# A change to a kernel

A Trainium2 kernel in raw Bass. Each change is traced through the code before it is run; then its result is given, and at the end why.

## The inputs

From the reference program:

~~~python
D_MODEL = 1024
BATCH = 1
SEQ = 256
DEPTH = 2
GRID_W = 64
CTX_LEN = 256
Q_BLOCK = 128
ROPE_BASE = 10000.0
EPS = 1e-6
MLA_HEADS = 8
MLA_NOPE = 64
MLA_ROPE = 32
MLA_QK = MLA_NOPE + MLA_ROPE
MLA_V = 64
MLA_Q_RANK = 384
MLA_KV_RANK = 256
GQA_HEADS = 8
GQA_KV_HEADS = 2
GQA_GROUP = GQA_HEADS // GQA_KV_HEADS
GQA_DIM = 64
FOUR_GROUPS = 4
FOUR_GROUP_DIM = 128
FOUR_WIDTH = FOUR_GROUPS * FOUR_GROUP_DIM
D_FF = 2816
CONV_W = 3
N_BRANCH = 3
KV_COLS = MLA_KV_RANK + MLA_ROPE + 2 * GQA_KV_HEADS * GQA_DIM
Q_COLS = MLA_Q_RANK + GQA_HEADS * GQA_DIM
FOUR_START = KV_COLS + Q_COLS
GATE_START = FOUR_START + FOUR_WIDTH
IN_COLS = GATE_START + N_BRANCH * D_MODEL
A_HEADS = 8
A_HEAD_DIM = 64
A_WIDTH = A_HEADS * A_HEAD_DIM
DILATED_PATTERNS = ((128, 1), (512, 4), (2048, 16))
A_HALF_STEPS = 64
A_BLOCK = 64
REL_BUCKETS = 32
REL_MAX_DISTANCE = 1024
B_HEADS = 4
B_KEY_DIM = 128
B_VAL_DIM = 256
B_K_WIDTH = B_HEADS * B_KEY_DIM
B_V_WIDTH = B_HEADS * B_VAL_DIM
CHUNK = 32
def setup_inputs(seed=0):
    out = dict(first_inputs(seed))
    for name, value in second_inputs(seed + 1).items():
        if name != "x":
            out[name + "_2"] = value
    return out
def setup_inputs(seed=0):
    import zlib
    import numpy as np
    out = dict(_drawn_inputs(seed))
    spreads = {}
    factors = {'ctx': 2.968,
     'b_mod': 3.808,
     'g_norm1': 8.0,
     'g_norm2': 6.056,
     'g_cq': 8.0,
     'g_ckv': 8.0,
     'g_qn_mla': 8.0,
     'g_kn_mla': 8.0,
     'g_qn_gqa': 8.0,
     'g_kn_gqa': 8.0,
     'conv_b': 8.0,
     'gla_gate_up_2': 2.674,
     'gla_gate_bias_2': 7.741,
     'gla_norm_2': 28.764,
     'hgrn_lower_bounds_2': 8.0,
     'hgrn_norm_2': 25.542,
     'rel_bias_2': 8.0}
    for name, (base, spread) in spreads.items():
        noise = np.random.default_rng([zlib.crc32(name.encode()), seed]).standard_normal(out[name].shape)
        drawn = base * np.exp(spread * noise) if base else spread * noise
        out[name] = __import__('jax').numpy.asarray(drawn.astype(out[name].dtype))
    for name, factor in factors.items():
        out[name] = (out[name] * factor).astype(out[name].dtype)
    return out
~~~

## The kernel

This version passes the check below. Parts that the changes do not touch are left out, as marked.

~~~python
from contextlib import ExitStack
import concourse.bass as bass
import numpy as np
from concourse import mybir
F32 = mybir.dt.float32
F32R = mybir.dt.float32r
U32 = mybir.dt.uint32
ALU = mybir.AluOpType
ACT = mybir.ActivationFunctionType
AX = mybir.AxisListType
P = 128
D = 1024
KD = D // P
SEQ = 256
DEPTH = 2
EPS = 1e-6
LN_EPS = 1e-5
HEADS = 8
NOPE, ROPE, MLA_QK, MLA_V = 64, 32, 96, 64
Q_RANK, KV_RANK = 384, 256
GQA_KV, GQA_DIM = 2, 64
# ... lines 22 to 29 stand in the diff
KF = D_FF // P
MOD = 6 * D
MOD_TILES = MOD // P
# ... lines 33 to 44 left out
GROUP = 2
C_GROUPS = C_HEADS // GROUP
CHUNK = 32
CHUNKS = SEQ // CHUNK
DEEPNORM_ALPHA = (2 * DEPTH) ** 0.25
DIFFS = 2 * SEQ - 1
BUCKETS = 32
MASKED = -1e30
RING = 2
PAIRS = 2
MERGE_ROWS = 18
SLOT = MERGE_ROWS * P
COLS = 256
CHUNK8 = KD * COLS
WIDE = 512
WIDE_ROWS = CHUNK8 // WIDE
DOWN_ROWS = (4, 4, 4, 4, 3, 3)
AFTER_DOWN = tuple(WIDE * k for k in DOWN_ROWS[1:] + (WIDE_ROWS,))
OUT_PARTS = 3
GEMM_BANKS = 4
SHEET_ROWS = [109, 88, 109, 88, 52, DEPTH * MOD_TILES, 2 * KD]
# ... lines 66 to 69 left out
FIRST_MOD = 2 * D // COLS
# ... lines 71 to 83 left out
        self.turn, self.made, self.reads = 0, 0, [0] * GEMM_BANKS
# ... lines 85 to 90 left out
    def event(self):
        self.made += 1
        return self.made_now()
    def made_now(self):
        return self.made if self.loop is None else self.loop[0] * self.loop[1] + self.made
    def reads_now(self, b, back=0):
        n = self.reads[b] - back
        return n if self.loop is None or not self.loop[2][b] else self.loop[0] * self.loop[2][b] + n
# ... lines 99 to 104 left out
        _, events, per, made, reads = self.loop
        assert self.made - made == events and [a - b for a, b in zip(self.reads, reads)] == per
        self.made = made + times * events
        self.reads = [r + times * p for r, p in zip(reads, per)]
# ... lines 109 to 111 left out
        self.sem, self.n, self.loop = sem, 0, None
    def next(self, by=1):
        self.n += by
        return self.now()
# ... lines 116 to 121 left out
        _, per, n = self.loop
# ... lines 123 to 127 left out
    def next(self, loads=1):
        s = self.n % RING
        self.n += 1
        return s, self.landed[s].next(16 * loads)
# ... lines 132 to 140 left out
def items_of(layer):
    return 4 if layer < DEPTH - 1 else 2
GQA_HEADS_OF = {"k": GQA_KV, "q": HEADS}
# ... lines 144 to 151 stand in the diff
    return t, at if at < HEADS else HEADS + at % 2 * (HEADS // GQA_KV) + (at - HEADS) // 2
def prep_tiles(layer):
# ... lines 154 to 156 left out
def two_block_kernel(nc, a, out):
    ctx = ExitStack()
    with ctx:
        def sb(name, shape, dt=F32):
            return ctx.enter_context(nc.sbuf_tensor(name, shape, dt))
        def sem(name):
            return ctx.enter_context(nc.semaphore(name))
        pb = [ctx.enter_context(nc.psum_tensor(f"bank{i}", [P, 512], F32)) for i in range(8)]
        x_tok = sb("x_tok", [P, 4, D])
# ... lines 166 to 169 left out
        cols = sb("cols", [P, len(SHEET_ROWS), max(SHEET_ROWS)])
        g_rows = sb("g_rows", [P, DEPTH, 320])
        sil_c = sb("sil_c", [P, KD, 2])
        mod_t = sb("mod_t", [P, DEPTH, MOD_TILES, 2])
        mod_gain = sb("mod_gain", [P, DEPTH, 2, KD, 2])
        eps = sb("eps", [P, 4])
        small = sb("small", [P, 96])
# ... lines 177 to 179 left out
        SIZES = (RING * SLOT, 2 * PAIRS * SLOT, 2 * KD * 512, 24576)
        RAW, SPLIT, ACTS, X = (sum(SIZES[:i]) for i in range(4))
# ... lines 182 to 193 left out
        def view(at, *shape):
            return shaped(rows(P, at, int(np.prod(shape))), shape)
# ... lines 196 to 202 left out
        w_co, w_fi = parts("weights", SPLIT, PAIRS, SLOT)
        hT = parts("normed", ACTS, KD, 512)
# ... lines 205 to 217 stand in the diff
        diff_sb = rows(HEADS, X + 21136, DIFFS)
        kT = view(SPLIT, 9, 512)
# ... lines 220 to 228 left out
        proj = view(X + 8192, 4, AT_GATE)
# ... lines 230 to 260 left out
        totals, spans = [[view(X + 13312 + (2 * e + d) * 2 * GROUP * CHUNKS, 2, GROUP * CHUNKS) for d in range(2)]
                         for e in range(2)]
# ... lines 263 to 279 left out
        gate_dram = nc.dram_tensor("gate_rows", [2 * DEPTH, 2 * KD, P], F32, kind="Internal").ap()
        diff_dram = nc.dram_tensor("bias_by_distance", [HEADS, DIFFS], F32, kind="Internal").ap()
# ... lines 282 to 288 stand in the diff
        dve_done, act_done = sem("dve_done"), sem("act_done")
        banks_cleared = sem("banks_cleared")
        silu_ready, diff_ready, diff_saved = sem("silu_ready"), sem("diff_ready"), sem("diff_saved")
        mid_ready, mid_coarse = sem("mid_ready"), sem("mid_coarse")
        mod_ready, gates_saved, gates_loaded = sem("mod_ready"), sem("gates_saved"), sem("gates_loaded")
        x_done = sem("x_done")
        gains_ready, tables_ready, gqa_ready = sem("gains_ready"), sem("tables_ready"), sem("gqa_ready")
        roots_ready, xn_ready = sem("roots_ready"), sem("xn_ready")
        h_coarse, h_ready, act_coarse = sem("h_coarse"), sem("h_ready"), sem("act_coarse")
        h_half, h_even, odd_ready = sem("h_half"), sem("h_even"), sem("odd_ready")
        ukv_loaded, uq_loaded, dft_loaded = sem("ukv_loaded"), sem("uq_loaded"), sem("dft_loaded")
        raw_ready, sq_ready, ssh_ready = sem("raw_ready"), sem("sq_ready"), sem("ssh_ready")
# ... lines 301 to 314 left out
        def kview(w):
            return w.rearrange("(k p) n -> p k n", p=P)
# ... lines 317 to 324 left out
        def _(pe):
# ... lines 326 to 331 left out
            def weights(loads=1):
                s, v = ring.next(loads)
                pe.wait_ge(landed[s], v)
                return raw_w[:, s, :]
            def release():
                slot_release.append(("mm", u.made))
            def split_weights(k, n, loads=1):
                ring.next(loads)
                p = fine.n % PAIRS
                pe.wait_ge(fine_ready, fine.next())
                slot_release.append(("fine", fine.n))
                return [w[:, p, 0:k * n].rearrange("p (k n) -> p k n", k=k) for w in (w_co, w_fi)]
# ... lines 344 to 348 left out
            def end(mm):
                mm.then_inc(gemm_done, 1)
                u.event()
# ... lines 352 to 355 left out
            def seen_next(s, by=1):
                pe.wait_ge(s, seen[s].next(by))
# ... lines 358 to 369 left out
            def transposes(ins, parts_in=P, width=P):
                ps = begin()
                for j, blk in enumerate(ins):
                    w = blk.shape[1]
                    mm = nc.tensor.transpose(ps[0:w, j * width:j * width + parts_in], blk, ident[0:parts_in, 0:parts_in])
                end(mm)
# ... lines 376 to 386 left out
            def token_rows(o, acts, a0, t, w, k_rows, n, first, last):
                for k in range(k_rows):
                    mm = three(o, [v[:, a0 + k, t * P:(t + 1) * P] for v in acts], [v[:, k, 0:n] for v in w],
                               first and k == 0, last and k == k_rows - 1)
                return mm
# ... lines 392 to 401 stand in the diff
                        if part == 1 and j == 0 and last_row:
                            token_rows(accs[j][:, 0:m], acts, WIDE_ROWS, t, w, WIDE_ROWS - 1, m, False, False)
# ... lines 404 to 412 left out
            def latent_product(acts, t, w, k_rows, n, c0):
# ... lines 414 to 417 left out
                end(mm)
            def first_product(i):
# ... lines 420 to 439 stand in the diff
                transposes([first_rows[:, m * P:(m + 1) * P] for m in range(4 * pair, 4 * pair + 4)], parts_in=MOD_ROWS)
            def keep_busy(n):
                for _ in range(n):
                    nc.tensor.matmul(pb[7][:, 0:P], ident[:, :], ident[:, :], start=True, stop=True)
            def xn_transposes(t):
# ... lines 445 to 451 stand in the diff
                pe.wait_ge(bank_read[b], n)
                transposes(pieces, parts_in=MOD_ROWS)
            mod_open = []
            def mod_half(early=False):
# ... lines 456 to 470 left out
                release()
                if half == 1 and early:
# ... lines 473 to 486 stand in the diff
                        token_product(hT, t - 1, w, COLS)
                if project:
# ... lines 489 to 499 stand in the diff
                for l in range(DEPTH):
                    ps = begin()
                    for j, (kind, which) in enumerate(GAIN_AT):
# ... lines 503 to 509 stand in the diff
                    seen_next(xn_ready)
# ... lines 511 to 740 left out
            pe.wait_ge(banks_cleared, GEMM_BANKS)
# ... lines 742 to 764 stand in the diff
                keep_busy(6)
# ... lines 766 to 961 left out
        def _(act):
# ... lines 963 to 973 left out
            def take():
                b = u.bank()
                act.wait_ge(gemm_done, u.event())
                return b, pb[b]
            def skip(n=1):
                for _ in range(n):
                    u.bank()
                    u.event()
            def read(ins, b):
                ins.then_inc(bank_read[b], 1)
            def step(ins):
                ins.then_inc(act_done, 1)
                done.next()
            def settle():
                act.wait_ge(act_done, done.now())
# ... lines 989 to 992 left out
            def seen_next(s, by=1):
                act.wait_ge(s, seen[s].next(by))
            def copy_out(dst, m=P, n=512):
                b, ps = take()
                read(nc.scalar.copy(dst, ps[0:m, 0:n]), b)
            def split(size, loads=1, ahead=0):
                s, v = ring.next(loads)
                act.wait_ge(landed[s], v)
                act.wait_ge(gemm_done, u.made_now() + ahead)
                p = coarse.n % PAIRS
                nc.scalar.copy(w_co[:, p, 0:size], raw_w[:, s, 0:size]).then_inc(coarse_ready, 1)
                coarse.next()
# ... lines 1005 to 1026 left out
                mod_halves[0] += 1
            def sqrt_table():
# ... lines 1029 to 1035 stand in the diff
            def row_root(t, updates):
                act.wait_ge(x_done, updates + t + 1)
# ... lines 1038 to 1040 left out
            def norm(l, second, nt, updates):
# ... lines 1042 to 1045 left out
                act.wait_ge(mod_ready, 1 + (l or second) + (l and second))
                before = seen[h_ready].n
                for t in range(nt):
# ... lines 1049 to 1053 left out
                    for k in range(4):
                        m = nc.scalar.activation(affine[:, t % 2, k, :], ps[:, k * P:(k + 1) * P], ACT.Identity,
                                                 scale=mod_gain[:, l, second, k, t // 2:t // 2 + 1],
                                                 bias=mod_t[:, l, 3 * KD * second + k, t // 2:t // 2 + 1])
# ... lines 1058 to 1060 left out
                    act.wait_ge(bank_read[b], u.reads_now(b))
                    settle()
# ... lines 1063 to 1076 stand in the diff
                        if t >= 1:
                            copy_out(proj[:, t - 1, 0:COLS], n=COLS)
                if not second:
                    copy_out(proj[:, nt - 1, 0:COLS], n=COLS)
                if second:
                    seen[h_even].next()
# ... lines 1083 to 1109 stand in the diff
                    if t < full:
                        at = 4 * KV_RANK + t * Q_RANK
                        step(nc.scalar.activation(lat_squares[:, at:at + Q_RANK], proj[:, t, AT_CQ:AT_CQ + Q_RANK], ACT.Square,
                                                  accum_out=small[:, 20 + t:21 + t]))
                settle()
                nc.scalar.activation(small[:, 24:28], small[:, 16:20], ACT.Sqrt, scale=1.0 / KV_RANK,
                                     bias=eps[:, 0:1]).then_inc(roots_ready, 1)
                nc.scalar.activation(small[:, 28:28 + full], small[:, 20:20 + full], ACT.Sqrt, scale=1.0 / Q_RANK,
                                     bias=eps[:, 0:1]).then_inc(roots_ready, 1)
# ... lines 1119 to 1191 left out
                    def copy(dst, src):
                        if t < ROPED_TILES:
                            return nc.scalar.copy(dst, src)
                        gain = 4 + int(kind == "k")
                        return nc.scalar.activation(dst, src, ACT.Identity, scale=gain_cols[:, l, gain:gain + 1])
# ... lines 1197 to 1365 left out
            act.wait_ge(x_loaded, 16)
            squares_of_x(range(2))
            settle()
# ... lines 1369 to 1382 stand in the diff
                heads_prep(l)
                attend(l)
# ... lines 1385 to 1599 left out
        def _(dve):
# ... lines 1601 to 1607 left out
            def take():
                b = u.bank()
                dve.wait_ge(gemm_done, u.event())
                return b, pb[b]
            def skip(n=1):
                for _ in range(n):
                    u.bank()
                    u.event()
            def read(ins, b):
                ins.then_inc(bank_read[b], 1)
            def step(ins):
                ins.then_inc(dve_done, 1)
                done.next()
            def settle():
                dve.wait_ge(dve_done, done.now())
            def link(ins):
                step(ins)
                settle()
# ... lines 1626 to 1629 left out
            def seen_next(s, by=1):
                dve.wait_ge(s, seen[s].next(by))
            def copy_out(dst, m=P, n=512):
                b, ps = take()
                read(nc.vector.tensor_copy(dst, ps[0:m, 0:n]), b)
# ... lines 1635 to 1657 left out
            def later():
                b = u.bank()
                return b, u.event(), u.reads_now(b)
# ... lines 1661 to 1663 left out
            def mod_out(unit, l, c, n):
                b, ps = made(unit)
                at = slice(2 * c, 2 * (c + n))
                bias = cols[:, 5, l * MOD_TILES + 2 * c:l * MOD_TILES + 2 * (c + n)]
                bias = bias.rearrange("p (m s) -> p m s", s=1).to_broadcast([P, 2 * n, 2])
                strips = ps[:, 0:2 * n * P].rearrange("p (m j r) -> p m r j", m=2 * n, j=MOD_STRIPS)[:, :, 0:2, :]
                link(nc.vector.tensor_reduce(mod_t[:, l, at, :], strips, AX.X, ALU.add))
                read(nc.vector.tensor_tensor(mod_t[:, l, at, :], mod_t[:, l, at, :], bias, ALU.add), b)
# ... lines 1672 to 1683 left out
            def mod_half(units=None, early=False):
# ... lines 1685 to 1688 left out
                if half == 1:
                    dve.wait_ge(gemm_done, n)
# ... lines 1691 to 1696 left out
            def other_gains(reads):
                copy_out(gate_rows, 2 * KD)
                b = (u.turn - 1) % GEMM_BANKS
                for j, n in enumerate(reads):
# ... lines 1701 to 1717 stand in the diff
                    for t in range(nt):
                        skip()
                        units.append(later())
                    for t in range(nt):
                        new = t + nt // 2
                        if new < nt:
                            if new >= 2:
                                dve.wait_ge(gemm_done, units[new - 2][1])
# ... lines 1726 to 1729 left out
                    return
# ... lines 1731 to 1745 stand in the diff
                b, ps = made(unit)
                reads = unit[2]
# ... lines 1748 to 1759 left out
                dve.wait_ge(bank_read[b], reads)
                settle()
                at = slice(t * P, (t + 1) * P)
                if second and t % 2 == 0:
                    nc.vector.tensor_copy(hT[0][:, 4:8, at], affine[:, t % 2, 4:8, :]).then_inc(h_half, 1)
                    seen[h_coarse].next()
                    return
                if second:
# ... lines 1768 to 1798 stand in the diff
                for t in range(2):
                    latent_rows(l, t)
            def latent_rows(l, t):
# ... lines 1802 to 1807 left out
                m.then_inc(xn_ready, 1)
            def latents(l):
                full = items_of(l)
                used = []
# ... lines 1812 to 2123 left out
            for b in range(GEMM_BANKS):
                nc.vector.memset(pb[b][:, 0:WIDE], 0.0).then_inc(banks_cleared, 1)
            for j, e in enumerate((EPS, MLA_QK * EPS, GQA_DIM * EPS, LN_EPS)):
                step(nc.vector.memset(eps[:, j:j + 1], e))
            nc.vector.memset(small[:, 95:96], 0.0).then_inc(mid_ready, 1)
# ... lines 2129 to 2164 stand in the diff
                    dve.wait_ge(diff_saved, 16)
                heads_prep(l)
# ... lines 2167 to 2481 left out
        def _(pool):
            loads = [0]
            def load(dst, src):
                pool.dma_start(dst, src).then_inc(loaded, 16)
                loads[0] += 1
# ... lines 2487 to 2517 left out
            def weight_fine():
# ... lines 2519 to 2522 left out
                for j in range(4):
# ... lines 2524 to 2528 left out
                        m.then_inc(pool_piece, 1)
                        pieces[0] += 1
# ... lines 2531 to 2537 stand in the diff
                    pool.wait_ge(h_coarse, before + t + 1)
                    pool.wait_ge(h_half, made + j + 1)
                    nc.gpsimd.tensor_tensor(hT[1][:, :, at], affine[:, 0, :, :], hT[0][:, :, at].bitcast(F32),
                                            ALU.subtract).then_inc(h_even, 1)
            updates = 0
            heads = 0
            for l in range(DEPTH):
                if l:
                    pool.wait_ge(x_done, updates)
# ... lines 2547 to 2553 stand in the diff
                pool.dma_start(w_uq_sb, kview(a["w_uq"][l])).then_inc(uq_loaded, 16)
                if l == 0:
                    pool.wait_ge(late_loaded, 16 * LATE_LOADS)
                for j, kind in enumerate(("q", "k")):
                    for table, rope, which, d in ((rope_mla, rope_m, 0, ROPE), (rope_gqa, rope_g, 1, GQA_DIM)):
                        at = GAIN_AT[kind, which] + (0 if which else NOPE)
                        gain = g_rows[:, l, at:at + d].rearrange("p (o f e) -> p o f e", o=1, f=2).to_broadcast([P, 4, 2, d // 2])
                        turns = rope[:, :, :, :].rearrange("p t s (o e) -> p (t s) o e", o=1).to_broadcast([P, 4, 2, d // 2])
                        nc.gpsimd.tensor_tensor(table[:, j].rearrange("p a (f e) -> p a f e", f=2), turns, gain,
                                                ALU.mult).then_inc(tables_ready, 1)
# ... lines 2564 to 2593 left out
                def fine(f):
                    nc.gpsimd.tensor_tensor(mid(mT_parts[1], f), mid(mT, f), mid(mT_parts[0], f).bitcast(F32),
                                            ALU.subtract).then_inc(m_done, 1)
# ... lines 2597 to 2628 left out
        def _(sp):
            n = [0]
            kinds = {"mm": gemm_done, "fine": fine_ready}
            def load(pieces):
                if n[0] >= RING:
                    kind, v = slot_release[n[0] - RING]
                    sp.wait_ge(kinds[kind], v)
                fill(n[0] % RING, pieces)
                n[0] += 1
# ... lines 2638 to 2647 left out
            def stream(times, slots, pieces_of):
# ... lines 2649 to 2652 left out
                with sp.Fori(1, times) as i:
                    for j in range(slots):
                        kind, v = slot_release[first + slots + j - RING]
                        sp.wait_ge(kinds[kind], i * per + (v - per))
                        fill((first + j) % RING, pieces_of(i, j))
                n[0] += slots * (times - 1)
            def chunks(w, start, end):
                for c in range(start, end, COLS):
                    load([w[:, :, c:min(c + COLS, end)]])
            def wide_chunks(w, start, end, k_rows):
                for c in range(start, end, WIDE):
# ... lines 2664 to 2678 stand in the diff
                w_gqa = a["w_br_gqa"][l].rearrange("(g k p) n -> g p k n", g=GQA_KV, p=GQA_DIM)
                w_gqa = [w_gqa[g] for g in range(GQA_KV)]
# ... lines 2681 to 2688 stand in the diff
                    mods = MOD_ORDER[-len(MOD_LATER):]
# ... lines 2690 to 2740 left out
    norm = 1.0 / np.sqrt(SEQ * P)
# ... lines 2742 to 2751 left out
    half, exact = BUCKETS // 2, BUCKETS // 4
# ... lines 2753 to 2788 left out
~~~

## The check

Each version is built for the chip and then run in the instruction-level simulator with its race detector on. The run must end, and the outputs must be finite and agree with the reference within bounds. A version can fail by a data race, a semaphore race, a deadlock, NaN or inf, wrong values, a read of memory that it has not written, or a refusal by the build. The simulator fills memory that was never written with NaN and refuses most reads of bytes that still belong to an earlier tile.

## Change 1, to the kernel above

~~~diff
--- before.py
+++ after.py
@@ -22,8 +22,6 @@
 AT_CKV, AT_KROPE, AT_KG, AT_VG = 0, 256, 288, 416
 AT_CQ, AT_QG, AT_FOUR, AT_GATE = 544, 928, 1440, 1952
 KV_COLS = AT_CQ
-AT_TAIL = 1792
-LATENTS_DONE = 768 + 512
 FOUR_GROUPS = 4
 WAVES = SEQ // 2 + 1
 D_FF = 2816
@@ -144,8 +142,16 @@
 GAIN_AT = {("q", 0): 0, ("k", 0): 96, ("q", 1): 192, ("k", 1): 256}
 ROPED_TILES = 2
 AB_FILLS = range(1, 9)
-def wide_tiles(layer, c):
-    return [(t, WIDE if t < items_of(layer) else min(WIDE, KV_COLS - c)) for t in range(4)
+def wide_spans(layer):
+    first = COLS if layer else WIDE
+    return [(c, min(WIDE, AT_GATE - c)) for c in range(first, AT_GATE, WIDE)][:3]
+def tail_span(layer):
+    c, width = wide_spans(layer)[-1]
+    return c + width, AT_GATE - c - width
+def latents_at(layer):
+    return [c for c, _ in wide_spans(layer) if c >= AT_QG][0]
+def wide_tiles(layer, c, width):
+    return [(t, width if t < items_of(layer) else min(width, KV_COLS - c)) for t in range(4)
             if t < items_of(layer) or c < KV_COLS]
 def scale_of(i):
     t, at = divmod(i, 16)
@@ -205,13 +211,14 @@
         last_co, last_fi = parts("last_weights", X + 8704, CHUNK8)
         squares = view(X, 4 * D)
         xn = view(X + 4096, 2, D)
+        xn_first = [xn[:, 0, :], xn[:, 1, :], view(X + 10656, D), view(X + 11680, D)]
         affine = view(X + 6144, 2, KD, P)
         sheets = view(X + 16000, len(SHEET_ROWS), P)
         first_rows = rows(MOD_ROWS, X + 8192, 2 * D)
         head_row = rows(MOD_ROWS, X + 15744, 8704).rearrange("p (a n) -> p a n", a=2)[:, :, 4096:4096 + COLS]
         wide_row = rows(MOD_ROWS, X + 24064, WIDE)
-        first_w = [view(at, CHUNK8) for at in [RAW + s * SLOT for s in range(RING)] + [SPLIT + s * SLOT for s in range(2 * PAIRS)]
-                   + [ACTS + s * CHUNK8 for s in range(FIRST_MOD - RING - 2 * PAIRS)]]
+        first_w = [view(at, CHUNK8) for at in (SPLIT, SPLIT + SLOT, X + 16896, X + 21648,
+                                               SPLIT + 2 * SLOT, SPLIT + 3 * SLOT, X + 12704, X + 2048)]
         onehot_sb = rows(BUCKETS, X + 20096, DIFFS)
         rel_sb = rows(BUCKETS, X + 20608, HEADS)
         lncount_sb = rows(HEADS, X + 20624, DIFFS)
@@ -282,7 +289,8 @@
         first_loaded = sem("first_loaded")
         x_loaded, ctx_loaded, loaded, late_loaded = sem("x_loaded"), sem("ctx_loaded"), sem("loaded"), sem("late_loaded")
         landed = [sem(f"weights_landed{i}") for i in range(RING)]
-        first_landed = [sem(f"first_landed{i}") for i in range(RING, FIRST_MOD)]
+        first_landed = [sem(f"first_landed{i}") for i in range(FIRST_MOD)]
+        gain_half, first_read = sem("gain_half"), sem("first_read")
         coarse_ready, fine_ready = sem("coarse_ready"), sem("fine_ready")
         gemm_done = sem("gemm_done")
         bank_read = [sem(f"bank_read{i}") for i in range(GEMM_BANKS)]
@@ -392,10 +400,10 @@
             def token_product(acts, t, w, n):
                 ps = begin()
                 end(token_rows(ps[:, 0:n], acts, 0, t, w, KD, n, True, True))
-            def wide_product(acts, tiles, loads=1, last_row=None):
+            def wide_product(acts, tiles, loads=1, last_row=None, width=WIDE):
                 accs = []
                 for part in range(2):
-                    w = split_weights(WIDE_ROWS, WIDE, loads if part == 0 else 1)
+                    w = split_weights(WIDE_ROWS, width, loads if part == 0 else 1)
                     for j, (t, m) in enumerate(tiles):
                         if part == 0:
                             accs.append(begin())
@@ -420,20 +428,14 @@
                 ps = begin()
                 for half in range(2):
                     c = 2 * i + half
-                    if c < RING:
-                        w = weights()[:, 0:CHUNK8]
-                    else:
-                        pe.wait_ge(first_landed[c - RING], 16)
-                        w = first_w[c]
-                    w = w.rearrange("p (k n) -> p k n", k=WIDE_ROWS)
+                    pe.wait_ge(first_landed[c], 16)
+                    w = first_w[c].rearrange("p (k n) -> p k n", k=WIDE_ROWS)
                     for k in range(WIDE_ROWS):
                         mm = nc.tensor.matmul(ps[32 * k:32 * k + 2, 0:WIDE], sil_c[:, WIDE_ROWS * half + k, :], w[:, k, :],
                                               start=(half == 0), stop=(half == 1))
                 end(mm)
-                for c in range(2 * i, min(2 * i + 2, RING)):
-                    release()
                 b = (u.turn - 1) % GEMM_BANKS
-                first_copied.append((b, u.reads[b]))
+                first_copied[i] = (b, u.reads[b])
             def first_transposes(pair):
                 b, n = first_copied[pair]
                 pe.wait_ge(bank_read[b], n)
@@ -445,7 +447,7 @@
                 seen_next(xn_ready)
                 for half in range(2):
                     transposes([xn[:, t % 2, k * P:(k + 1) * P] for k in range(4 * half, 4 * half + 4)])
-            first_copied = []
+            first_copied = {}
             mod_copied = []
             def mod_turn():
                 b, n, pieces = mod_copied.pop()
@@ -473,14 +475,13 @@
                     mod_copied.append((b, n, [head_row[:, m // 2, m % 2 * P:(m % 2 + 1) * P] for m in range(4)]))
                 elif half == 1:
                     mod_copied.append((b, n, [wide_row[:, m * P:(m + 1) * P] for m in range(4)]))
-            def norm(nt, project=False, started=0):
+            def norm(nt, project=False):
                 for t in range(nt):
                     if t == nt - 1 and not project:
                         keep_busy(11 if nt == 4 else 4)
-                    if t >= started:
-                        xn_transposes(t)
+                    xn_transposes(t)
                     if project and t == 1:
-                        keep_busy(4 if started else 12)
+                        keep_busy(12)
                         w = split_weights(KD, COLS)
                     if project and t >= 1:
                         seen_next(h_ready)
@@ -489,11 +490,13 @@
                     seen_next(h_ready)
                     token_product(hT, nt - 1, w, COLS)
             def project(l):
-                for c in range(COLS, AT_TAIL, WIDE):
-                    wide_product(hT, wide_tiles(l, c))
-                w = split_weights(KD, AT_GATE - AT_TAIL)
-                for t in range(items_of(l)):
-                    token_product(hT, t, w, AT_GATE - AT_TAIL)
+                for c, width in wide_spans(l):
+                    wide_product(hT, wide_tiles(l, c, width), width=width)
+                _, width = tail_span(l)
+                if width:
+                    w = split_weights(KD, width)
+                    for t in range(items_of(l)):
+                        token_product(hT, t, w, width)
                 projected.append(u.made)
             def gain_transposes():
                 pe.wait_ge(late_loaded, 16 * LATE_LOADS)
@@ -503,7 +506,17 @@
                         at, d = GAIN_AT[kind, which], GQA_DIM if which else MLA_QK
                         mm = nc.tensor.transpose(ps[0:d, j * P:(j + 1) * P], g_rows[:, l, at:at + d], ident[:, :])
                     end(mm)
+            def first_turns(t, half):
+                if half == 0:
+                    seen_next(xn_ready)
+                for k in (4 * half, 4 * half + 2):
+                    transposes([xn_first[t][:, j * P:(j + 1) * P] for j in (k, k + 1)])
+            def first_rows_of(half, t, w):
+                seen_next(h_ready)
+                return token_rows(pb[4 + t][:, :], hT, WIDE_ROWS * half, t, w, WIDE_ROWS, WIDE, half == 0, half == 1)
             def latents(l):
+                if l == 0:
+                    pe.wait_ge(first_read, 4)
                 for t in range(4):
                     if t in MOD_LATENT:
                         mod_half(early=True)
@@ -742,23 +755,39 @@
             transposes([sheets[0:2 * KD, C_SHEET, :]], parts_in=2 * KD)
             pe.wait_ge(silu_ready, 1)
             first_product(0)
-            first_product(1)
+            first_product(2)
             pe.wait_ge(loaded, 16 * OTHER_LOADS)
             for s in range(C_SHEET):
                 transposes([sheets[0:SHEET_ROWS[s], s, :]], parts_in=SHEET_ROWS[s])
+            first_transposes(0)
+            first_transposes(2)
+            for t in range(2):
+                first_turns(t, 0)
             ps = begin()
             end(nc.tensor.matmul(ps[0:HEADS, 0:DIFFS], rel_sb, onehot_sb, start=True, stop=True))
-            first_transposes(0)
+            keep_busy(6)
+            w = split_weights(WIDE_ROWS, WIDE)
+            for t in range(2):
+                first_rows_of(0, t, w)
+            first_product(1)
+            for t in range(2, 4):
+                first_turns(t, 0)
+            first_rows_of(0, 2, w)
+            first_product(3)
             first_transposes(1)
-            keep_busy(4)
-            first_product(2)
-            first_transposes(2)
-            xn_transposes(0)
-            first_product(3)
             first_transposes(3)
-            keep_busy(9)
+            first_turns(0, 1)
+            end(first_rows_of(0, 3, w))
+            first_turns(1, 1)
+            first_turns(2, 1)
+            w = split_weights(WIDE_ROWS, WIDE)
+            end(first_rows_of(1, 0, w))
+            first_turns(3, 1)
+            for t in range(1, 4):
+                end(first_rows_of(1, t, w))
             for l in range(DEPTH):
-                norm(4, project=True, started=int(l == 0))
+                if l:
+                    norm(4, project=True)
                 project(l)
                 latents(l)
                 heads_prep(l)
@@ -1029,7 +1058,8 @@
                 step(nc.scalar.activation(small[:, 94:95], eps[:, 0:1], ACT.Sqrt))
             def squares_of_x(tiles):
                 for t in tiles:
-                    step(nc.scalar.activation(squares[:, t * D:(t + 1) * D], x_tok[:, t, :], ACT.Square, accum_out=small[:, t:t + 1]))
+                    step(nc.scalar.activation(squares[:, t % 2 * D:(t % 2 + 1) * D], x_tok[:, t, :], ACT.Square,
+                                              accum_out=small[:, t:t + 1]))
             def roots_of_x(t0, t1):
                 nc.scalar.activation(small[:, 4 + t0:4 + t1], small[:, t0:t1], ACT.Sqrt, scale=1.0 / D,
                                      bias=eps[:, 0:1]).then_inc(roots_ready, 1)
@@ -1063,14 +1093,7 @@
                     nc.scalar.copy(hT[0][:, 0:4, t * P:(t + 1) * P], affine[:, t % 2, 0:4, :]).then_inc(h_coarse, 1)
                     if updates and t == 0 and nt > 3:
                         row_root(3, updates - nt)
-                    if l == second == 0 and t < 2:
-                        act.wait_ge(ctx_loaded, 16)
-                        squares_of_x([t + 2])
-                        settle()
-                        roots_of_x(t + 2, t + 3)
                     skip()
-                    if t == l == second == 0:
-                        skip(2)
                     if not second:
                         if t == nt - 1:
                             split(CHUNK8)
@@ -1083,27 +1106,82 @@
                     seen[h_ready].next()
                 else:
                     seen[h_ready].next(nt)
+            def half_norm(t, half):
+                if t >= 2:
+                    act.wait_ge(h_ready, 4 * half + t - 1)
+                b, ps = take()
+                for j in range(2):
+                    k = 4 * half + j
+                    m = nc.scalar.activation(affine[:, t % 2, k, :], ps[:, j * P:(j + 1) * P], ACT.Identity,
+                                             scale=mod_gain[:, 0, 0, k, t // 2:t // 2 + 1], bias=mod_t[:, 0, k, t // 2:t // 2 + 1])
+                    if j == 0:
+                        step(m)
+                read(m, b)
+                act.wait_ge(bank_read[b], u.reads_now(b))
+                settle()
+                nc.scalar.copy(hT[0][:, 4 * half:4 * half + 2, t * P:(t + 1) * P],
+                               affine[:, t % 2, 4 * half:4 * half + 2, :]).then_inc(h_coarse, 1)
+                skip()
+            def first_copy(t, made):
+                act.wait_ge(gemm_done, made)
+                nc.scalar.copy(proj[:, t, 0:WIDE], pb[4 + t][:, :]).then_inc(first_read, 1)
+            def first_norm():
+                skip(2)
+                act.wait_ge(gain_half, 1)
+                half_norm(0, 0)
+                half_norm(1, 0)
+                skip()
+                act.wait_ge(ctx_loaded, 16)
+                squares_of_x([2, 3])
+                settle()
+                roots_of_x(2, 4)
+                skip()
+                half_norm(2, 0)
+                half_norm(3, 0)
+                split(CHUNK8)
+                skip(3)
+                act.wait_ge(mod_ready, 1)
+                half_norm(0, 1)
+                u.event()
+                half_norm(1, 1)
+                half_norm(2, 1)
+                done_0 = u.event()
+                half_norm(3, 1)
+                first_copy(0, done_0)
+                split(CHUNK8)
+                u.event()
+                first_copy(2, u.event())
+                u.event()
+                seen[h_ready].next(8)
             def project(l):
-                for c in range(COLS, AT_TAIL, WIDE):
-                    split(CHUNK8)
+                spans, (at, tail) = wide_spans(l), tail_span(l)
+                sizes = [CHUNK8 if width == WIDE else WIDE_ROWS * width for _, width in spans]
+                for j, (c, width) in enumerate(spans):
+                    split(sizes[j])
                     u.event()
-                    split(CHUNK8 if c + WIDE < AT_TAIL else KD * (AT_GATE - AT_TAIL))
-                    if c == LATENTS_DONE:
+                    if j + 1 < len(spans):
+                        split(sizes[j + 1])
+                    elif tail:
+                        split(KD * tail)
+                    if c == latents_at(l):
                         latent_roots(l)
-                    for t, m in wide_tiles(l, c):
+                    for t, m in wide_tiles(l, c, width):
                         if t % 2 == 0:
                             copy_out(proj[:, t, c:c + m], n=m)
                         else:
                             skip()
-                for t in range(items_of(l)):
-                    if t % 2 == 0:
-                        copy_out(proj[:, t, AT_TAIL:AT_GATE], n=AT_GATE - AT_TAIL)
-                    else:
-                        skip()
+                if tail:
+                    for t in range(items_of(l)):
+                        if t % 2 == 0:
+                            copy_out(proj[:, t, at:AT_GATE], n=tail)
+                        else:
+                            skip()
             def latent_roots(l):
                 full = items_of(l)
                 sqrt_table()
                 evacuated()
+                if l == 0:
+                    act.wait_ge(first_read, 4)
                 for t in range(4):
                     step(nc.scalar.activation(lat_squares[:, t * KV_RANK:(t + 1) * KV_RANK], proj[:, t, AT_CKV:AT_CKV + KV_RANK],
                                               ACT.Square, accum_out=small[:, 16 + t:17 + t]))
@@ -1369,14 +1447,14 @@
             act.wait_ge(gains_ready, 1)
             roots_of_x(0, 2)
             skip(2)
-            [ring.next() for _ in range(RING)]
             for s in range(C_SHEET):
                 copy_out(cols[:, s, 0:SHEET_ROWS[s]], n=SHEET_ROWS[s])
             split(CHUNK8)
-            skip(5)
+            first_norm()
             updates = 0
             for l in range(DEPTH):
-                norm(l, 0, 4, updates)
+                if l:
+                    norm(l, 0, 4, updates)
                 project(l)
                 act.wait_ge(diff_saved, 16)
                 latents(l)
@@ -1701,17 +1779,19 @@
                     dve.wait_ge(bank_read[j], u.reads_now(b) if j == b else n)
                 step(gains(0, 1))
                 gains(1, 0).then_inc(mod_ready, 1)
-            def gains(l, second):
+            def gains(l, second, k0=0, n=KD):
                 sec, g = (4, T_G2) if second else (1, T_G1)
-                gain = cols[:, 2 * l, g:g + KD].rearrange("p (k s) -> p k s", s=1).to_broadcast([P, KD, 2])
-                return nc.vector.scalar_tensor_tensor(out=mod_gain[:, l, second, :, :], in0=mod_t[:, l, sec * KD:(sec + 1) * KD, :],
+                gain = cols[:, 2 * l, g + k0:g + k0 + n].rearrange("p (k s) -> p k s", s=1).to_broadcast([P, n, 2])
+                return nc.vector.scalar_tensor_tensor(out=mod_gain[:, l, second, k0:k0 + n, :],
+                                                      in0=mod_t[:, l, sec * KD + k0:sec * KD + k0 + n, :],
                                                       scalar=1.0, in1=gain, op0=ALU.add, op1=ALU.mult)
-            def xn_of(t):
-                nc.vector.tensor_scalar(xn[:, t % 2, :], x_tok[:, t, :], small[:, 8 + t:9 + t], None, ALU.mult).then_inc(xn_ready, 1)
+            def xn_of(t, dst=None):
+                dst = xn[:, t % 2, :] if dst is None else dst
+                nc.vector.tensor_scalar(dst, x_tok[:, t, :], small[:, 8 + t:9 + t], None, ALU.mult).then_inc(xn_ready, 1)
             def norm_begin(t0, t1):
                 seen_next(roots_ready)
                 link(nc.vector.reciprocal(small[:, 8 + t0:8 + t1], small[:, 4 + t0:4 + t1]))
-            def norm(l, second, nt, first=None, started=0, between=None):
+            def norm(l, second, nt):
                 used = []
                 if second:
                     units = []
@@ -1731,15 +1811,14 @@
                 for t in range(nt):
                     if t >= 2:
                         dve.wait_ge(gemm_done, used[t - 2])
-                    if t >= started:
-                        norm_begin(t, t + 1)
-                        xn_of(t)
+                    norm_begin(t, t + 1)
+                    xn_of(t)
                     if t >= 1:
-                        norm_out(l, t - 1, second, used, first if t == 1 else None, between if t == 1 else None)
+                        norm_out(l, t - 1, second, used)
                 norm_out(l, nt - 1, second, used)
                 fine(CHUNK8)
                 skip()
-            def norm_out(l, t, second, used, unit=None, between=None):
+            def norm_out(l, t, second, used, unit=None):
                 if unit is None:
                     skip()
                     unit = later()
@@ -1768,31 +1847,97 @@
                     link(nc.vector.tensor_tensor(hT[0][:, 4:8, at], affine[:, t % 2, 4:8, :], affine[:, t % 2, 4:8, :], ALU.max))
                 else:
                     link(nc.vector.tensor_copy(hT[0][:, 4:8, at], affine[:, t % 2, 4:8, :]))
+                seen_next(h_coarse)
+                nc.vector.tensor_tensor(hT[1][:, :, at], affine[:, t % 2, :, :], hT[0][:, :, at].bitcast(F32),
+                                        ALU.subtract).then_inc(h_ready, 1)
+            def half_norm(t, half, between=None):
+                skip()
+                b, ps = take()
+                at, at_k = slice(t * P, (t + 1) * P), slice(4 * half + 2, 4 * half + 4)
+                for j in range(2):
+                    k = 4 * half + 2 + j
+                    m = nc.vector.tensor_scalar(affine[:, t % 2, k, :], ps[:, j * P:(j + 1) * P],
+                                                mod_gain[:, 0, 0, k, t // 2:t // 2 + 1], mod_t[:, 0, k, t // 2:t // 2 + 1],
+                                                ALU.mult, ALU.add)
+                    if j == 0:
+                        step(m)
+                read(m, b)
+                dve.wait_ge(bank_read[b], u.reads_now(b))
+                settle()
+                link(nc.vector.tensor_copy(hT[0][:, at_k, at], affine[:, t % 2, at_k, :]))
                 if between:
                     between()
                 seen_next(h_coarse)
-                nc.vector.tensor_tensor(hT[1][:, :, at], affine[:, t % 2, :, :], hT[0][:, :, at].bitcast(F32),
+                at_k = slice(4 * half, 4 * half + 4)
+                nc.vector.tensor_tensor(hT[1][:, at_k, at], affine[:, t % 2, at_k, :], hT[0][:, at_k, at].bitcast(F32),
                                         ALU.subtract).then_inc(h_ready, 1)
+            def first_copy(t, made):
+                dve.wait_ge(gemm_done, made)
+                nc.vector.tensor_copy(proj[:, t, 0:WIDE], pb[4 + t][:, :]).then_inc(first_read, 1)
+            def first_gains(half):
+                for c in (2 * half, 4 + 2 * half):
+                    mod_out(later(), 0, c, 2)
+                settle()
+                b = (u.turn - 1) % GEMM_BANKS
+                dve.wait_ge(bank_read[b], u.reads_now(b))
+                return gains(0, 0, 4 * half, 4)
+            def first_norm():
+                first_gains(0).then_inc(gain_half, 1)
+                dve.wait_ge(gain_half, 1)
+                half_norm(0, 0, lambda: fine(CHUNK8))
+                half_norm(1, 0)
+                b, ps = take()
+                read(nc.vector.tensor_tensor(diff_sb, ps[0:HEADS, 0:DIFFS], lncount_sb, ALU.add), b)
+                dve.wait_ge(bank_read[b], u.reads_now(b))
+                nc.vector.memset(small[:, 95:96], 0.0).then_inc(diff_ready, 1)
+                norm_begin(2, 4)
+                for t in range(2, 4):
+                    xn_of(t, xn_first[t])
+                first_row(1)
+                half_norm(2, 0)
+                half_norm(3, 0)
+                fine(CHUNK8)
+                first_row(3)
+                first_gains(1).then_inc(mod_ready, 1)
+                dve.wait_ge(mod_ready, 1)
+                half_norm(0, 1)
+                u.event()
+                half_norm(1, 1)
+                half_norm(2, 1)
+                u.event()
+                half_norm(3, 1)
+                first_copy(1, u.event())
+                fine(CHUNK8)
+                u.event()
+                first_copy(3, u.event())
             def project(l):
-                for c in range(COLS, AT_TAIL, WIDE):
-                    fine(CHUNK8)
+                spans, (at, tail) = wide_spans(l), tail_span(l)
+                sizes = [CHUNK8 if width == WIDE else WIDE_ROWS * width for _, width in spans]
+                for j, (c, width) in enumerate(spans):
+                    fine(sizes[j])
                     u.event()
-                    fine(CHUNK8 if c + WIDE < AT_TAIL else KD * (AT_GATE - AT_TAIL))
-                    if c == LATENTS_DONE:
+                    if j + 1 < len(spans):
+                        fine(sizes[j + 1])
+                    elif tail:
+                        fine(KD * tail)
+                    if c == latents_at(l):
                         latent_begin(l)
-                    for t, m in wide_tiles(l, c):
+                    for t, m in wide_tiles(l, c, width):
                         if t % 2 == 1:
                             copy_out(proj[:, t, c:c + m], n=m)
                         else:
                             skip()
-                for t in range(items_of(l)):
-                    if t % 2 == 1:
-                        copy_out(proj[:, t, AT_TAIL:AT_GATE], n=AT_GATE - AT_TAIL)
-                    else:
-                        skip()
+                if tail:
+                    for t in range(items_of(l)):
+                        if t % 2 == 1:
+                            copy_out(proj[:, t, at:AT_GATE], n=tail)
+                        else:
+                            skip()
             def latent_begin(l):
                 full = items_of(l)
                 evacuated()
+                if l == 0:
+                    dve.wait_ge(first_read, 4)
                 seen_next(roots_ready, 2)
                 step(nc.vector.reciprocal(small[:, 56:60], small[:, 24:28]))
                 link(nc.vector.reciprocal(small[:, 60:60 + full], small[:, 28:28 + full]))
@@ -2129,36 +2274,20 @@
             nc.vector.memset(gain_cols[:, :, :], 1.0).then_inc(gains_ready, 1)
             skip()
             def first_row(i):
-                slots[0] += len(range(2 * i, min(2 * i + 2, RING)))
                 copy_out(first_rows[:, i * WIDE:(i + 1) * WIDE], MOD_ROWS, WIDE)
-            for i in range(2):
-                first_row(i)
-                if i == 0:
-                    dve.wait_ge(x_loaded, 16)
-                    norm_begin(0, 2)
-                    xn_of(0)
-                    xn_of(1)
+            first_row(0)
+            dve.wait_ge(x_loaded, 16)
+            norm_begin(0, 2)
+            for t in range(2):
+                xn_of(t, xn_first[t])
+            first_row(2)
             skip(C_SHEET)
             evacuated()
             dve.wait_ge(loaded, 16 * OTHER_LOADS)
-            b, ps = take()
-            read(nc.vector.tensor_tensor(diff_sb, ps[0:HEADS, 0:DIFFS], lncount_sb, ALU.add), b)
-            dve.wait_ge(bank_read[b], u.reads_now(b))
-            nc.vector.memset(small[:, 95:96], 0.0).then_inc(diff_ready, 1)
-            mod_out(later(), 0, 0, 2)
-            mod_out(later(), 0, 2, 2)
-            first_row(2)
-            mod_out(later(), 0, 4, 2)
-            skip()
-            first_unit = later()
-            first_row(3)
-            mod_out(later(), 0, 6, 2)
-            settle()
-            dve.wait_ge(bank_read[(u.turn - 1) % GEMM_BANKS], u.reads_now((u.turn - 1) % GEMM_BANKS))
-            gains(0, 0).then_inc(mod_ready, 1)
-            dve.wait_ge(mod_ready, 1)
+            first_norm()
             for l in range(DEPTH):
-                norm(l, 0, 4, None if l else first_unit, 2, None if l else lambda: fine(CHUNK8))
+                if l:
+                    norm(l, 0, 4)
                 project(l)
                 latents(l)
                 if l == 0:
@@ -2531,7 +2660,7 @@
                     else:
                         m.then_inc(fine_ready, 1)
             def even_fine(l):
-                before, made = 4 + 8 * l, 2 * l
+                before, made = 8 + 8 * l, 2 * l
                 for j in range(items_of(l) // 2):
                     t = 2 * j
                     at = slice(t * P, (t + 1) * P)
@@ -2547,7 +2676,7 @@
                 else:
                     pool.wait_ge(diff_ready, 1)
                     pool.dma_start(diff_dram, diff_sb).then_inc(diff_saved, 16)
-                    pool.wait_ge(h_ready, 1)
+                    pool.wait_ge(h_ready, 8)
                     late_loads()
                 pool.dma_start(w_ukv_sb, kview(a["w_ukv"][l])).then_inc(ukv_loaded, 16)
                 pool.wait_ge(gemm_done, projected[l])
@@ -2664,15 +2793,20 @@
                     for k in range(0, k_rows, WIDE_ROWS):
                         load([w[:, k:k + WIDE_ROWS, c:c + WIDE]])
             w_mod = [kview(a["w_mod"][l]) for l in range(DEPTH)]
-            for c in range(FIRST_MOD):
+            def first_chunk(c):
                 i, half = divmod(c, 2)
                 piece_of = w_mod[0][:, WIDE_ROWS * half:WIDE_ROWS * (half + 1), i * WIDE:(i + 1) * WIDE]
-                if c < RING:
-                    load([piece_of])
-                else:
-                    sp.dma_start(first_w[c].rearrange("p (k n) -> p k n", k=WIDE_ROWS), piece_of).then_inc(first_landed[c - RING], 16)
-            chunks(kview(a["w_in"][0]), 0, COLS)
+                sp.dma_start(first_w[c].rearrange("p (k n) -> p k n", k=WIDE_ROWS), piece_of).then_inc(first_landed[c], 16)
+            w_in = kview(a["w_in"][0])
+            for c in (0, 1, 4, 5):
+                first_chunk(c)
+            load([w_in[:, 0:WIDE_ROWS, 0:WIDE]])
             sp.dma_start(x_tok[:, 2:4, :], a["ctx"][0].rearrange("(t p) d -> p t d", p=P)).then_inc(ctx_loaded, 16)
+            for c in (2, 3):
+                first_chunk(c)
+            load([w_in[:, WIDE_ROWS:KD, 0:WIDE]])
+            for c in (6, 7):
+                first_chunk(c)
             for l in range(DEPTH):
                 w_in = kview(a["w_in"][l])
                 w_br = [kview(a[w][l]) for w in ("w_br_mla", "w_four")]
@@ -2681,8 +2815,12 @@
                 w_o, w_up, w_down = kview(a["w_o"][l]), kview(a["w_up"][l]), kview(a["w_down"][l])
                 if l:
                     chunks(w_in, 0, COLS)
-                wide_chunks(w_in, COLS, AT_TAIL, KD)
-                load([w_in[:, :, AT_TAIL:AT_GATE]])
+                for c, width in wide_spans(l):
+                    for k in range(0, KD, WIDE_ROWS):
+                        load([w_in[:, k:k + WIDE_ROWS, c:c + width]])
+                at, tail = tail_span(l)
+                if tail:
+                    load([w_in[:, :, at:AT_GATE]])
                 if l == 0:
                     mods = MOD_ORDER[:-len(MOD_LATER)]
                 else:
~~~

### Trace

1. Hunks in order.
 - Constants: `wide_spans`, `tail_span` and `latents_at` replace `AT_TAIL` and `LATENTS_DONE`.
 - Views: `xn_first` is added; `first_w` moves out of RAW and ACTS.
 - Semaphores: eight `first_landed`, plus `gain_half` and `first_read`.
 - PE: `wide_product` takes a width; `first_product` waits only `first_landed`; `first_copied` is a dict; `norm` loses `started`; `project` runs on spans; `first_turns` and `first_rows_of` (pb[4..7]) are added; `latents` waits `first_read`; the opening is reordered.
 - ACT: `squares` folds by `t % 2`; `half_norm`, `first_copy`, `first_norm` and span-based `project` are added.
 - DVE: `gains` by half; `xn_of(dst)`; the same new helpers.
 - Pool: `before = 8 + 8 * l`, and h_ready 8 before `late_loads`.
 - SP: new load order.

2. Map, in floats. RING*SLOT = 2*18*128 = 4608, so SPLIT = 4608, ACTS = 13824, X = 22016. `first_w` covers w_co slots 0 and 1 (c = 0, 1), X+16896..18944 (c=2), X+21648..23696 (c=3), w_fi slots 0 and 1 (c = 4, 5), X+12704..14752 (c=6) and X+2048..4096 (c=7). Printed neighbours: sheets end at X+16896, diff_sb (511 wide) ends at X+21647, wide_row starts at X+24064, and xn_first[2..3] is X+10656..12704. The folded `squares` writes X..X+2048, clear of c=7. Some views are left out, so overlap with those is not decided here.

3. Does the first `split` destroy a mod chunk? It writes w_co slot 0, where c=0 lay. ACT has by then copied the sheets, whose units follow products 0 and 2 on PE, and `act.wait_ge(gemm_done, u.made_now() + ahead)` covers them. Matmuls complete in program order (the Trainium skill, TensorE page), so c = 0, 1, 4, 5 are consumed. DVE's w_fi write follows coarse work on the same slot. No overwrite.

4. Do the unit counts agree? PE after the sheets: FT0, FT2, T00 (2), T10 (2), REL, P1, T20 (2), T30 (2), P3, FT1, FT3, T01 (2), event, T11 (2), T21 (2), event, T31 (2), three events. ACT: skip(2), half norms at take+skip, skip, skip, two half norms, skip(3), half norm, event, two half norms, `done_0`, half norm, event, event inside `first_copy(2, ...)`, event. DVE: two `mod_out`, two half norms at skip+take, take REL, `first_row(1)`, two half norms, `first_row(3)`, two `mod_out`, half norm, event, two half norms, event, half norm, three events. All sequences match, and the even/odd turn goes to ACT (k = 4h, 4h+1) and DVE (4h+2, 4h+3).

5. Modulation tiles. FT0 and FT2 give tiles 0..3 and 8..11; `mod_out` with c = 0 and 4, n = 2, names exactly those. c = 2 and 6 name 4..7 and 12..15 from FT1 and FT3. `gains(0, 0, 4 * half, 4)` reads scale tiles 8+k0. ACT waits `gain_half` 1, then `mod_ready` 1. The two `mod_gain` halves use disjoint k.

6. Could affine be overwritten early? At t=2, half 0, ACT waits h_ready 1; t=3 waits 2; half 1 waits 5 and 6. Each is the subtract that read that buffer. Half 1 uses k 4..7, disjoint from half 0. DVE overwrites only columns that its own queue read earlier, and the `settle()` in the half norm between covers those reads.

7. Weight slots. Splits: half 0 into slot 0, half 1 into slot 1, span 0 part 0 into slot 0. The third split waits for T31, after rows(0,3), the last reader of slot 0. The fourth, in `project`, has counted rows(1,3), the last reader of slot 1. DVE's three `fine` calls correspond. Ring loads now begin with w_in, and the removed `ring.next()` calls, `release` and `slots[0] +=` go together. SP's third load takes `slot_release[0]` = ("fine", 1).

8. Layer 0 spans: c = 512, 1024, 1536, widths 512, 512, 416; the tail is 0. Splits total 2+6 = 8; before they were 1+6+1 = 8, so pair parity survives. Ring loads fall from 10 to 8, also even. Layer 1: 256, 768, 1280 and tail 1792/160, as before. `latents_at` gives 1024 for layer 0, when columns through 1023 are copied, past AT_QG = 928. The 416 load is 4*416 = 1664, matching the split size and `split_weights(WIDE_ROWS, width)`.

9. PSUM pb[4..7]. Each bank holds one accumulation; half 0 starts it, half 1 stops it. Does `keep_busy` reset pb[7]? `keep_busy(6)` precedes rows(0,3), and layer 0 skips `norm`. Later use of these banks comes after `latents`, which waits `first_read` 4. Readers wait on the event of their own product, while PE writes a different bank, so no collision (the Trainium skill, PSUM page).

10. `first_copy` targets are X+8192+1952t, 512 wide. t=0 and t=1 cover first_rows, last read by FT1/FT3, which precede. t=2 (12096..12608) covers xn_first[3]; its product follows T31. t=3 lies in c=6, consumed by P3. All readers precede the gemm_done value waited for. ACT and DVE wait `first_read` 4 before reading the latents; 4 is the total, so no subset can meet it.

11. Deadlock? P1 is behind rows(0,1), which needs h_ready 2; DVE delivers that before `first_row(1)`. Rows(0,2) needs h_ready 3, from T20, earlier on PE. FT3 needs `first_row(3)`, behind DVE's second `fine`, which needs ACT's split after T30 and an ungated load. T11 needs FT1's bank read, in `first_gains(1)`, which needs FT3, already issued. ctx loading is ungated. No cycle.

12. Other counters. xn_ready: four increments, four takes in half 0. roots_ready: one for (0,2), one for (2,4), both consumed. h_coarse: eight, so Pool's 8 and 16 are right. h_ready: eight on PE, and ACT advances by 8. Pool holds `late_loads` and w_ukv until h_ready 8, after T31 and every mod product, so a landing in reused X space would be safe from them.

13. Forecast: no fault emerges from the printed lines. The riskiest new access is ACT's copy into proj[:, 2, 0:512] over xn_first[3], closed by waiting on the event of rows(1,2), issued after `first_turns(3, 1)`. The remaining doubt is unseen views in X. A pass is expected.

Verdict before the run: it passes the check (chance of passing: 82 in 100).

### Result

The version failed with a data race.

~~~text
RaceCondition: Single-core race (core 0)
WRITE(region3) without proper synchronization with prior op READ(region3) which is PE instruction #4085, but this WRITE is only synchronized with PE instructions through #4084.
Prior Instruction I-3181 :  PE Matmult wait:S[bank_read3]>=74 out=[dt.float32@bank3_set:[[512, 128], [1, 128]]] in=[dt.float32@ident_set:[[128, 128], [1, 128]], dt.float32@region3_set+4096:[[24576, 128], [1, 128]]] start_tensor_calc=True stop_tensor_calc=True is_transpose=True tile_size=(128, 128) tile_position=(0, 0) 
Current Instruction I-12974 : DVE TensorScalarPtr wait:S[dve_done]>=286 out=[dt.float32@region3_set+4096:[[24576, 128], [1, 1024]]] in=[dt.float32@x_tok_set:[[4096, 128], [1, 1024]], dt.float32@small_set+8:[[96, 128], [1, 1]]] op0=AluOpType.mult reverse0=False op1=AluOpType.bypass reverse1=False apply_transpose=False is_tensor_scalar_addr=False is_scalar_tensor_tensor=False is_tensor_tensor_scan=False negate_second_output=False  update:S[xn_ready]++1
~~~

## Trying a fix

The message has DVE writing 1024 floats at region3+4096, which is `xn[:, 0, :]`, from `x_tok` row 0 and `small` column 8: `xn_of(0)`. PE #4085 transposes that slot first; DVE is ordered only through PE #4084. The old call was `norm(l, 0, 4, None if l else first_unit, 2, ...)`: `started` was 2 in both layers, so `norm` never made tiles 0 and 1. Layer 1's first two are then likely made in left-out lines at the end of layer 0. The change drops `started` and runs `norm_begin` and `xn_of` for every t, so `norm(l, 0, 4)` makes both tiles again, with no wait on their readers, and takes two extra `roots_ready` and gives two extra `xn_ready`. The repair must start those calls at tile 2; an added wait would leave the counts wrong.

~~~diff
--- before.py
+++ after.py
@@ -1812,6 +1812,6 @@
                     if t >= 2:
                         dve.wait_ge(gemm_done, used[t - 2])
-                    norm_begin(t, t + 1)
-                    xn_of(t)
+                        norm_begin(t, t + 1)
+                        xn_of(t)
                     if t >= 1:
                         norm_out(l, t - 1, second, used)
~~~

Layer 1 again makes only tiles 2 and 3 inside `norm`, each behind `used[t - 2]`, as before the change, and `xn_ready` and `roots_ready` regain their old totals. The opening does not use this function, so its four tiles stay as they are. Layer 1's spans equal the old ones. What remains is a fault later in layer 1 that this race hid, such as a changed unit or bank count meeting a left-out line; that is less likely than a pass. Chance of passing: 88 in 100.

The patched version passed the check.

The pass confirms that the repeated tiles in layer 1 were the fault and that no second one lay behind them in the simulator; the patched version was not run on a chip. The patch cures it and gives up no part of the change. That tiles 0 and 1 are made in left-out lines was a guess. "regain their old totals" is false for `roots_ready`: the new opening posts and takes two, where the old one had three.

## Why change 1 failed

What decides the case is that a buffer may be rewritten only when its last reader is ordered before the write; the message reports that this order is missing.

Before the change `if t >= started`, with `started` at 2 in both layers, protected these lines. Each write that DVE's loop still made had `dve.wait_ge(gemm_done, used[t - 2])` in front of it.

A chip would likely be harmed (not run). The repeat probably writes equal values, but two `xn_ready` too many let a later wait of PE pass before its tile is written, and two `seen_next(roots_ready)` too many may hang DVE.

The trace in hindsight. No step visited DVE's `norm` in layer 1. Step 1 notes that "`norm` loses `started`" for PE only, and its DVE line omits the same loss. Step 12 closed the counters with "xn_ready: four increments, four takes in half 0" and "roots_ready: one for (0,2), one for (2,4), both consumed". Both counts hold for layer 0's first norm alone; nothing recounted layer 1. Step 13's "no fault emerges from the printed lines" was therefore false: the removed argument and the unguarded DVE loop both stand in the diff, and the riskiest access was not ACT's copy into proj.

The two engines' removed arguments had to be read apart: DVE's was a plain 2 between neighbours that read `None if l else ...`, while PE's was `int(l == 0)`. In layer 1 PE's four takes stay, while the posts of DVE's loop rise from two to four. The patched version brings them back to two.

To carry over. When a default or start argument is removed from a helper, evaluate the old call for every layer and on each engine separately, then recount that helper's increments and waits in the layers that still call it.
